# A change to a kernel

A Trainium2 kernel in raw Bass. Each change is traced through the code before it is run; then its result is given, and at the end why.

## The inputs

From the reference program:

~~~python
D_MODEL = 1024
BATCH = 1
SEQ = 512
DEPTH = 2
DEC_BATCH = 1
DEC_SEQ = 64
PAST_LEN = 256
CHUNK = 64
MLA_HEADS = 8
MLA_Q_RANK = 384
MLA_KV_RANK = 256
MLA_NOPE = 64
MLA_ROPE = 32
MLA_V = 64
MLA_SCALE = (MLA_NOPE + MLA_ROPE) ** -0.5
RET_HEADS = 4
RET_DK = 64
RET_DV = 128
BAND_HEADS = 8
BAND_HD = 64
BAND_PREV_CHUNKS = 8
BAND_WINDOW = BAND_PREV_CHUNKS * CHUNK
MAX_REL = 128
MEM_LEN = 256
MEM_HEADS = 4
MEM_HD = 128
D_FF = 4 * D_MODEL
N_BRANCH = 3
ROPE_THETA = 10000.0
EPS = 1e-6
Q_BLOCK = 128
NEG_INF = -1e30
IN_SIZES = (MLA_Q_RANK, MLA_KV_RANK, MLA_ROPE,
            RET_HEADS * RET_DK, RET_HEADS * RET_DK, RET_HEADS * RET_DV, RET_HEADS * RET_DV,
            BAND_HEADS * BAND_HD, BAND_HEADS * BAND_HD, BAND_HEADS * BAND_HD,
            N_BRANCH * D_MODEL)
IN_WIDTH = sum(IN_SIZES)
kernel_name = 'hybrid_mla_retention_band_stream_step'
~~~

The reference program's inputs, by name, type and shape:

~~~text
x_prompt: float32 [1, 512, 1024]
x_sample: float32 [1, 64, 1024]
cache_mla_ckv: float32 [2, 1, 256, 256]
cache_mla_kpe: float32 [2, 1, 256, 32]
state_ret: float32 [2, 1, 4, 64, 128]
cache_band_k: float32 [2, 1, 256, 8, 64]
cache_band_v: float32 [2, 1, 256, 8, 64]
cache_mem_k: float32 [2, 1, 256, 4, 128]
cache_mem_v: float32 [2, 1, 256, 4, 128]
mem_prompt: float32 [1, 256, 1024]
g_pre_mix: float32 [2, 1024]
w_in: float32 [2, 1024, 6816]
g_mla_q: float32 [2, 384]
w_mla_uq: float32 [2, 384, 8, 96]
g_mla_kv: float32 [2, 256]
w_mla_ukv: float32 [2, 256, 8, 128]
g_ret_gn: float32 [2, 512]
band_rel_bias: float32 [2, 8, 257]
w_br_a: float32 [2, 512, 1024]
w_br_b: float32 [2, 512, 1024]
w_br_c: float32 [2, 512, 1024]
b_gate: float32 [2, 3072]
w_out: float32 [2, 1024, 1024]
g_post_mix: float32 [2, 1024]
g_pre_mem: float32 [2, 1024]
g_mem: float32 [2, 1024]
w_mem_q: float32 [2, 1024, 4, 128]
w_mem_k: float32 [2, 1024, 4, 128]
w_mem_v: float32 [2, 1024, 4, 128]
w_mem_o: float32 [2, 4, 128, 1024]
g_post_mem: float32 [2, 1024]
g_pre_ff: float32 [2, 1024]
w_up: float32 [2, 1024, 4096]
w_down: float32 [2, 4096, 1024]
g_post_ff: float32 [2, 1024]
~~~

## The kernel

This version passes the check below. Parts that the changes do not touch are left out, as marked.

~~~python
from contextlib import ExitStack
import numpy as np
import concourse.bass as bass
from concourse import mybir
F32 = mybir.dt.float32
F32R = mybir.dt.float32r
ALU = mybir.AluOpType
ACT = mybir.ActivationFunctionType
AX_X = mybir.AxisListType.X
P = 128
DEPTH = 2
D = 1024
SEQ, DEC, PAST, MEM = 512, 64, 256, 256
NT = SEQ + DEC
HALF = NT // 2
KEYS = NT + PAST
KT = D // P
MLA_HEADS, NOPE, ROPE, MLA_V = 8, 64, 32, 64
QK = NOPE + ROPE
MASKS = 4
QR, CR = 384 // P, 256 // P
RET_HEADS, RET_DK, RET_DV = 4, 64, 128
BAND_HEADS, BAND_HD = 8, 64
MEM_HEADS, MEM_HD = 4, 128
# ... lines 25 to 56 left out
Q_TILES = [(i * P, (0, (i + 1) * P), [(j * P, j) for j in range(i + 1)]) for i in range(SEQ // P)]
Q_TILES.append((NT - P, (SEQ, DEC + PAST), [(DEC, 4), (DEC + P, 5), (0, 6)]))
MEM_TILES = [(i * P, (0, MEM), [(0, 0), (P, 1)]) for i in range(SEQ // P)]
MEM_TILES.append((NT - P, (MEM, MEM), [(0, 2), (P, 3)]))
NQ = len(Q_TILES)
# ... lines 62 to 71 left out
        for step, off in enumerate(offsets):
# ... lines 73 to 75 left out
PLAN_MLA = plan(MLA_HEADS, NQ, (-1, 0, 1, 2))
PLAN_BAND = plan(BAND_HEADS // 2, 2 * NQ, (2, 5, 7, 7))
# ... lines 78 to 83 left out
FEED_MLA = feed(MLA_HEADS, NQ, [(-1, 0), (-1, 1), (-1, 2), (0, 0), (0, 1), (0, 2), (1, 0), (2, 2)])
# ... lines 85 to 89 left out
    for step, off in enumerate(steps):
# ... lines 91 to 93 left out
PLAN_MEM = plan(MEM_HEADS, NQ, (0, 1, 2, 0))
# ... lines 95 to 98 left out
HALVES = [(0, HALF, 0), (512, HALF, HALF)]
# ... lines 100 to 105 left out
SQUARES = 4 * KT + 3 + QR + CR
STORES = 2 + 2 * 2 + 2 * (BAND_HEADS // 2) + 2 * MEM_HEADS
LAYER_LOADS = 7
RET_LOADS = 2
DVE_PHASES = 4
AHEAD = dict(sq=KT, ask=KT, rounded=KT, done=1)
def build(nc, x_in, mem_in, w_in, ckv_in, kpe_in, state_in, bandk_in, bandv_in, memk_in, memv_in,
          bias_in, gain_in, gain_x_in, const_in, rope_in, mask_in, y_out, ckv_out, kpe_out, retp_out, rets_out,
          bandk_out, bandv_out, memk_out, memv_out):
    with ExitStack() as ctx:
# ... lines 116 to 119 left out
        def sem(name):
            return ctx.enter_context(nc.semaphore(name))
        def tiles(ap, k):
            return ap.rearrange("p (k n) -> p k n", k=k)
        x_sb = sb("x", KT * NT)
        m_sb = sb("m", KT * NT)
        tmp_sb = sb("tmp", 2 * NT)
        rstd = sb("rstd", NT)
# ... lines 128 to 140 left out
        raw = sb("raw", RAW * D)
        w_hi = sb("w_hi", RING * D, F32R)
        w_lo = sb("w_lo", RING * D, F32R)
        arena = sb("arena", 3 * KT * NT + 2 * QR * NT + 2 * CR * KEYS, F32R)
        X, M = tiles(x_sb[:, :], KT), tiles(m_sb[:, :], KT)
        TMP, Q, K = tiles(tmp_sb[:, :], 2), tiles(q_sb[:, :], 2), tiles(k_sb[:, :], 2)
# ... lines 147 to 155 left out
        UPD = tiles(prob_sb[:, 0:2 * NT], 2)
# ... lines 157 to 177 left out
        scores_ps = bank("scores", 2)
# ... lines 179 to 189 left out
        def g_col(name, i):
            if name == "next":
                return gain_x[:, i:i + 1]
            return gain[:, GAINS[name] + i:GAINS[name] + i + 1]
        IDENT = cst("ident", 0, P)
        ONES = cst("ones", 0, P)
        raw_loaded = [sem(f"raw_loaded{i}") for i in range(RAW)]
        hi_done, lo_done = sem("hi_done"), sem("lo_done")
        job_done, job_free, gate_done = sem("job_done"), sem("job_free"), sem("gate_done")
        sq_ready, sq_used = sem("sq_ready"), sem("sq_used")
        act_asked, act_done = sem("act_asked"), sem("act_done")
        ready = sem("ready")
        out_rounded = sem("out_rounded")
        rounded = sem("rounded")
        score_done, negmax, exp_done, probs = sem("score_done"), sem("negmax"), sem("exp_done"), sem("probs")
        turn_done, turned, out_done, out_free = sem("turn_done"), sem("turned"), sem("out_done"), sem("out_free")
        x_loaded, c_loaded = [sem(f"x_loaded{i}") for i in range(KT // 2)], sem("c_loaded")
        layer_loaded, r_loaded = sem("layer_loaded"), sem("r_loaded")
        kv_loaded = [sem(f"kv_loaded{i}") for i in range(2)]
        b_loaded = [sem(f"b_loaded{i}") for i in range(2)]
        mem_loaded = [sem(f"mem_loaded{i}") for i in range(2)]
        mem_split, gain_x_loaded = sem("mem_split"), sem("gain_x_loaded")
# ... lines 212 to 217 stand in the diff
        block = ctx.enter_context(nc.Block())
        @block.tensor
        def _(pe):
# ... lines 221 to 224 left out
            def add_squares(k, kt, pieces=HALVES):
                for po, nn, so in pieces:
                    mm = pe.matmul(scores_ps[:, po:po + nn], ONES, SQ[:, k % 2, so:so + nn],
                                   start=(k == 0), stop=(k == kt - 1))
                mm.then_inc(sq_used, 1)
            for l in range(DEPTH):
# ... lines 231 to 240 left out
                def evicted(but=0):
                    pe.wait_ge(job_free, l * JOBS + at["job"] + n["job"] - but + 2)
# ... lines 243 to 252 left out
                def stat(k, kt, pieces=HALVES):
                    n["sq"] += 1
                    pe.wait_ge(sq_ready, l * SQUARES + n["sq"])
                    add_squares(k, kt, pieces)
                def stat_m():
# ... lines 258 to 261 left out
                    pe.wait_ge(sq_ready, l * SQUARES + n["sq"])
# ... lines 263 to 265 left out
                def project(*args, **kw):
                    for _ in project_by_k(*args, **kw):
                        pass
                def project_by_k(s, kt, hl, at_col=0, step=P, m=P, pieces=HALVES, each_ready=0, stats=False,
                                 each_split=False, amid=None, aside=False):
                    ps = slot_aside() if aside else slot()
                    for k in range(kt):
                        if k:
                            yield
# ... lines 275 to 282 left out
                        c = at_col + k * step
                        for w, x in ((WHI, hl[0]), (WHI, hl[1]), (WLO, hl[0])):
                            for po, nn, so in pieces:
                                mm = pe.matmul(ps[0:m, po:po + nn], w[:, s, c:c + m], x[:, k, so:so + nn],
                                               start=(k == 0 and w is WHI and x is hl[0]),
                                               stop=(k == kt - 1 and w is WLO))
                    mm.then_inc(job_done, 1)
                def project_pair():
                    jobs = [(unit(), slot()) for _ in range(2)]
                    for k in range(KT):
                        stat(k, KT)
                        wait_ready()
                        for s, ps in jobs:
                            for w, x in ((WHI, U_HL[0]), (WHI, U_HL[1]), (WLO, U_HL[0])):
                                for po, nn, so in HALVES:
                                    mm = pe.matmul(ps[:, po:po + nn], w[:, s, k * P:(k + 1) * P], x[:, k, so:so + nn],
                                                   start=(k == 0 and w is WHI and x is U_HL[0]),
                                                   stop=(k == KT - 1 and w is WLO))
                            if k == KT - 1:
                                mm.then_inc(job_done, 1)
                def plain(lhsT, rhs, m=P, pieces=HALVES):
                    ps = slot()
                    for po, nn, so in pieces:
                        mm = pe.matmul(ps[0:m, po:po + nn], lhsT, rhs[:, so:so + nn], start=True, stop=True)
                    mm.then_inc(job_done, 1)
                def turn_values(toks, but=0):
                    evicted(but)
# ... lines 310 to 314 left out
                def scores(i, head):
                    t0, (c, w), _ = head["tiles"][i]
                    rows = head["rows"]
                    it = n["item"]
                    s = it % 2
                    pe.wait_ge(exp_done, l * ITEMS + it + 1)
                    pe.matmul(score_ps[s][:, 0:w], head["q"][0:rows, t0:t0 + P], K[0:rows, head["k"], c:c + w],
                              start=True, stop=True).then_inc(score_done, 1)
                    n["item"] += 1
                def turn(it, i, head):
                    pe.wait_ge(probs, l * ITEMS + it + 1)
                    pe.wait_ge(turned, l * ITEMS + it + 1)
                    for j, (c, _) in enumerate(head["tiles"][i][2]):
                        mm = pe.transpose(turn_ps[:, j * P:(j + 1) * P], PROB[:, it % 3, c:c + P], IDENT)
                    mm.then_inc(turn_done, 1)
                def weigh(it, i, head):
# ... lines 331 to 333 left out
                    for j, (_, t) in enumerate(kts):
                        mm = pe.matmul(out_ps[:, 0:P], V[:, head["vs"], t, :], probT[:, j * P:(j + 1) * P],
                                       start=(j == 0), stop=(j == len(kts) - 1))
                    mm.then_inc(out_done, 1)
                def gates():
# ... lines 339 to 351 stand in the diff
                        for g in places.get((j, gap), ()):
                            next(groups[g], None)
# ... lines 354 to 362 stand in the diff
                                evicted(but=1)
                                values_job = n["job"]
                            scores(flat[j + 2][1], flat[j + 2][0])
                        fill(j, 0)
                        if j and (j - 1) % per_group == 0:
                            pe.wait_ge(job_free, l * JOBS + values_job + 2)
                        if j:
                            weigh(base + j - 1, flat[j - 1][1], flat[j - 1][0])
                        fill(j, 1)
                        if j < len(flat):
                            turn(base + j, flat[j][1], flat[j][0])
                        fill(j, 2)
                def attend(heads, steps, when):
                    flat = [(h, i) for h in heads for i in range(NQ)]
                    base = n["item"]
                    groups = [steps(g) for g in range(1 + max(g for w in when.values() for g, _ in w))]
                    for g, step in when[-1]:
                        groups[g][step]()
                    evicted()
                    for h, i in flat[:2]:
                        scores(i, h)
                    per_group = len(flat) // len(groups)
                    for j in range(len(flat) + 1):
                        if j + 2 < len(flat):
                            if (j + 2) % per_group == 0:
                                evicted(but=1)
                                values_job = n["job"]
                            scores(flat[j + 2][1], flat[j + 2][0])
                        if j > 1 and (j - 1) % per_group == 0:
                            pe.wait_ge(job_free, l * JOBS + values_job + 2)
                        if j:
                            weigh(base + j - 1, flat[j - 1][1], flat[j - 1][0])
                        if j < len(flat):
                            turn(base + j, flat[j][1], flat[j][0])
                        for g, step in when.get(j, ()):
                            groups[g][step]()
# ... lines 399 to 412 left out
                def latent_stats(*which):
                    def add():
                        for k, kt in which:
                            stat(k, kt)
                    return add
# ... lines 418 to 421 left out
                def pieces_mla(h):
                    s = unit()
                    past = dict(at_col=QR * P, pieces=[(0, PAST, NT)])
                    if h == 0:
                        wait_ready()
                        yield from project_by_k(s, CR, CKV_HL, **past)
                        for k in range(CR):
                            stat(k, CR)
                        wait_ready()
# ... lines 431 to 436 stand in the diff
                        yield from project_by_k(s, CR, CKV_HL, **past)
                        yield
                        yield from project_by_k(s, QR, ZQ_HL)
# ... lines 440 to 446 stand in the diff
                project(unit(), KT, U_HL)
                for p in range(RET_HEADS // 2):
                    project(unit(), KT, U_HL)
                    evicted(but=1)
# ... lines 451 to 453 left out
                    evicted(but=1)
# ... lines 455 to 458 left out
                    for j in range(2):
                        r0, r1 = j * RET_DK, (j + 1) * RET_DK
                        turn_values(chunks, but=4)
# ... lines 462 to 466 left out
                        evicted(but=1)
# ... lines 468 to 484 left out
                        evicted()
# ... lines 486 to 489 left out
                for _ in range(2):
                    project(unit(), KT, U_HL)
                branch(wait_ready, ahead=4)
                def pieces_band(p):
# ... lines 494 to 499 stand in the diff
                         for h in range(BAND_HEADS)]
                attend_fed(heads, pieces_band, FEED_BAND)
                def memory_stats(e2):
# ... lines 503 to 507 left out
                def steps_mem(h):
# ... lines 509 to 515 left out
                    def keys():
                        project(unit(), KT, MEM_HL, pieces=[(0, MEM, 0)], amid=None if h else stat_m)
                    def values_t():
                        project(unit(), KT, MEM_HL, pieces=[(0, MEM, 0)], aside=(h == 1))
                    def values():
                        c = h % 2 * MEM
                        turn_values([(c, P, 0), (c + P, P, 1)], but=int(h == 0))
                    return [keys, values_t, values, query]
                heads = [dict(q=Q[:, h % 2], k=h % 2, rows=P, tiles=MEM_TILES, vs=h % 2)
                         for h in range(MEM_HEADS)]
                for h, step in MEM_FIRST:
                    steps_mem(h)[step]()
                attend(heads, steps_mem, PLAN_MEM)
# ... lines 529 to 550 left out
                chunk()
                stat_m()
                if n["job"] % 2:
                    plain(IDENT, ONES, pieces=[(0, P, 0)])
# ... lines 555 to 563 stand in the diff
            def lo(g, u):
                pool.wait_ge(hi_done, g + 1)
                nc.gpsimd.tensor_tensor(WLO[:, u % RING, :], RAWS[:, u % RAW, :], WHI[:, u % RING, :].bitcast(F32),
                                        ALU.subtract).then_inc(lo_done, 1)
            with pool.Fori(0, DEPTH * UNITS, RING) as g:
                for j in range(RING):
                    lo(g + j, j)
            for j in range(LEAD - 1):
                lo(DEPTH * UNITS + j, j)
        @block.scalar
        def _(act):
# ... lines 575 to 592 left out
            def round_hi(dst, src, name, i):
                return act.activation(dst, src, ACT.Copy, scale=g_col(name, i))
            for k in range(KT):
                act.wait_ge(act_asked, k + 1)
                round_hi(U_HL[0][:, k], X[:, k], "next", k).then_inc(rounded, 1)
                act.wait_ge(sq_used, k + 1)
                act.activation(SQ[:, k % 2], X[:, k], ACT.Square).then_inc(sq_ready, 1)
# ... lines 600 to 605 left out
            root_of_sum(rstd[:, :], D)
            for l in range(DEPTH):
# ... lines 608 to 620 left out
                def evicted():
                    act.wait_ge(job_free, l * JOBS + at["job"] + n["job"] + 2)
                def square(k, src, w=NT):
                    act.wait_ge(sq_used, l * SQUARES + n["sq"] + 1)
                    n["sq"] += 1
                    act.activation(SQ[:, k % 2, 0:w], src, ACT.Square).then_inc(sq_ready, 1)
                def root_of(dst, features, w=NT):
                    act.wait_ge(sq_used, l * SQUARES + n["sq"] + 2)
                    root_of_sum(dst, features, w)
                def prepare_x(name):
                    for k in range(KT):
                        asked()
                        round_hi(U_HL[0][:, k], X[:, k], name, k).then_inc(rounded, 1)
                        square(k, X[:, k])
# ... lines 635 to 637 left out
                def exps(i, head):
                    it = n["item"]
                    s = it % 2
                    w = head["tiles"][i][1][1]
                    act.wait_ge(negmax, l * ITEMS + it + 1)
                    src = PROB[:, it % 3, 0:w] if head["bias"] else score_ps[s][:, 0:w]
                    act.activation(PROB[:, it % 3, 0:w], src, ACT.Exp, bias=small[:, s * 4 + 1:s * 4 + 2],
                                   accum_out=small[:, s * 4 + 2:s * 4 + 3]).then_inc(exp_done, 1)
                    n["item"] += 1
# ... lines 647 to 649 left out
                    w = len(kts) * P
                    act.activation(probT[:, 0:w], turn_ps[:, 0:w], ACT.Copy).then_inc(turned, 1)
                def round_output(it, i, head):
                    t0, t1, c0 = out_tokens(head["tiles"], i)
# ... lines 654 to 665 stand in the diff
                        if j:
                            round_output(base + j - 1, flat[j - 1][1], flat[j - 1][0])
                        if j < len(flat):
                            copy_turned(base + j, flat[j][1], flat[j][0])
                        for g, step in when.get(j, ()):
                            steps(g)[step]()
                def round_merged(k):
                    for j in range(2):
                        ins = act.activation(U_HL[0][:, k + j], M[:, k + j], ACT.Copy)
                    ins.then_inc(rounded, 1)
                def branch(b, after=None, ahead=0):
                    first = n["job"] - ahead
                    for e in range(KT):
                        gate = GATES_EARLY[e] if b == 1 and e < ahead else TMP[:, e % 2]
                        if e >= ahead:
                            place()
                            n["job"] += 1
                            evicted()
                        else:
                            act.wait_ge(job_free, l * JOBS + first + e + 1 + 2)
                        act.activation(gate, gate, ACT.Sigmoid,
                                       bias=g_col("b_gate", b * KT + e)).then_inc(gate_done, 1)
# ... lines 688 to 696 left out
                def latent(i):
# ... lines 698 to 705 left out
                    if k == kt - 1:
                        ins.then_inc(rounded, 1)
                        root_of((rstd2 if i < QR else rstd_c)[:, :], kt * P)
# ... lines 709 to 714 left out
                def count(jobs, places=0):
                    def step():
                        for _ in range(places):
                            place()
                        n["job"] += jobs
                    return step
                def steps_mla(h):
# ... lines 722 to 724 left out
                heads = [dict(tiles=Q_TILES, bias=False, o=(h // 2, h % 2 * 64, h % 2 * 64 + 64)) for h in range(MLA_HEADS)]
                attend(heads, steps_mla, PLAN_MLA)
# ... lines 727 to 732 left out
                for p in range(RET_HEADS // 2):
                    placed(2)
                    placed()
                    evicted()
# ... lines 737 to 752 left out
                def steps_band(p):
# ... lines 754 to 756 left out
                heads = [dict(tiles=Q_TILES, bias=True, o=(h // 2, h % 2 * 64, h % 2 * 64 + 64)) for h in range(BAND_HEADS)]
                attend(heads, steps_band, PLAN_BAND)
# ... lines 759 to 767 left out
                root_of(rstd_m[:, :], D, MEM)
                evicted()
# ... lines 770 to 773 left out
                evicted()
                square(KT - 1, M[:, KT - 1])
                root_of(rstd[:, :], D)
                def steps_mem(h):
                    return [count(1, 1), count(1, 1), count(1), both if h == 0 else count(1, 1)]
                def both():
                    for _ in range(2):
                        place()
                        n["job"] += 1
                heads = [dict(tiles=MEM_TILES, bias=False, o=(h, 0, P)) for h in range(MEM_HEADS)]
                for h, step in MEM_FIRST:
# ... lines 785 to 791 stand in the diff
                evicted()
                square(KT - 1, M[:, KT - 1])
                root_of(rstd[:, :], D)
                prepare_x("pre_ff")
                root_of(rstd[:, :], D)
# ... lines 797 to 808 left out
                evicted()
                square(KT - 1, M[:, KT - 1])
                root_of(rstd[:, :], D)
# ... lines 812 to 820 stand in the diff
        def _(dve):
            v = nc.vector
            dve.sem_inc(job_free, 2)
            dve.sem_inc(out_free, 1)
            dve.sem_inc(phase_done, 1)
# ... lines 826 to 828 left out
            dve.drain()
# ... lines 830 to 834 left out
            for k in range(KT):
                dve.wait_ge(rounded, k + 1)
                v.scalar_tensor_tensor(out=U_HL[1][:, k], in0=X[:, k], scalar=g_col("next", k),
                                       in1=U_HL[0][:, k].bitcast(F32), op0=ALU.mult, op1=ALU.subtract)\
                    .then_inc(ready, 1)
            for l in range(DEPTH):
# ... lines 841 to 858 left out
                def split(src, hi, lo):
                    v.tensor_copy(hi, src)
                    dve.drain()
# ... lines 862 to 865 left out
                def scale_job(dst, aside=False):
                    s = job(aside)
                    free(v.tensor_tensor(halves(dst), job_halves(s), halves(rstd[:, :]), ALU.mult))
                def store(ins=None):
                    n["store"] += 1
                    dve.drain()
                    dve.sem_inc(store_asked, 1)
                def wait_stores():
                    dve.wait_ge(stored, (l * STORES + n["store"]) * 16)
                def lows(tiles_of, name, hl, k0, k1):
                    n["rounded"] += 1
                    dve.wait_ge(rounded, l * ROUNDS + n["rounded"])
                    for k in range(k0, k1):
                        if name:
                            ins = v.scalar_tensor_tensor(out=hl[1][:, k], in0=tiles_of(k), scalar=g_col(name, k),
# ... lines 881 to 884 left out
                def invert(ap):
                    wait_act()
                    v.reciprocal(ap, ap)
                    dve.drain()
                def add_square(k):
                    if k < KT - 1:
                        dve.drain()
                        dst = rstd2[:, :] if k else SUM
                        ins = v.tensor_tensor(dst, M[:, k], M[:, k], ALU.mult)
                        if k:
                            dve.drain()
# ... lines 896 to 901 stand in the diff
                                               in1=rstd[:, :], op0=ALU.mult, op1=ALU.mult)
                    def low(k):
                        is_ready(lows(lambda i: X[:, i], following, U_HL, k, k + 1))
                    invert(rstd[:, :])
                    for step in between.get(-1, ()):
                        step()
                    normed(0)
                    for k in range(KT):
                        dve.drain()
                        ask(v.tensor_tensor(X[:, k], X[:, k], UPD[:, k % 2], ALU.add))
# ... lines 912 to 915 left out
                        for step in between.get(k, ()):
                            step()
                    low(KT - 1)
                def maxima(i, head):
# ... lines 920 to 924 left out
                    if head["bias"] is not None:
# ... lines 926 to 929 left out
                        for a, b, x in parts:
                            v.scalar_tensor_tensor(out=PROB[:, it % 3, a:b], in0=score_ps[s][:, a:b], scalar=BAND_HD ** -0.5,
                                                   in1=BIAS[:, h % 2, x:x + b - a], op0=ALU.mult, op1=ALU.add)
                        dve.drain()
# ... lines 934 to 937 left out
                def normalise(it, i, head):
# ... lines 939 to 942 left out
                    dve.drain()
                    v.tensor_scalar(PROB[:, it % 3, 0:w], PROB[:, it % 3, 0:w], small[:, s * 4 + 3:s * 4 + 4], None,
                                    ALU.mult).then_inc(probs, 1)
                def split_output(it, i, head):
                    t0, t1, c0 = out_tokens(head["tiles"], i)
                    ot, o0, o1 = head["o"]
# ... lines 949 to 961 stand in the diff
                        if j:
                            for g, step in when.get(j - 1, ()):
                                steps(g)[step]()
                        if j + 2 < len(flat):
                            maxima(flat[j + 2][1], flat[j + 2][0])
                        if j:
                            split_output(base + j - 1, flat[j - 1][1], flat[j - 1][0])
                def merged(k):
                    is_ready(lows(lambda i: M[:, i], None, U_HL, k, k + 2))
                def branch(first, after=None, ahead=0, last=False, early=()):
                    for e in range(KT):
# ... lines 973 to 983 left out
                        if first:
                            free(v.tensor_tensor(halves(M[:, e]), job_halves(s), halves(gate), ALU.mult))
                        else:
                            v.tensor_tensor(halves(gate), job_halves(s), halves(gate), ALU.mult)
                            dve.drain()
                            free(v.tensor_tensor(M[:, e], M[:, e], gate, ALU.add))
                        if e % 2:
                            dve.drain()
                            if after:
                                after(e // 2)
                invert(rstd[:, :])
# ... lines 995 to 998 left out
                dve.drain()
                v.tensor_tensor(RTMP[NOPE:QK, :], TMP[QK:P, 0], SIN[QK:P, :], ALU.mult)
                v.tensor_tensor(TMP[NOPE:QK, 0], TMP[NOPE:QK, 0], COS[NOPE:QK, :], ALU.mult)
                dve.drain()
                for b in range(2):
                    v.tensor_tensor(K[NOPE:QK, b, 0:NT], TMP[NOPE:QK, 0], RTMP[NOPE:QK, :], ALU.add)
# ... lines 1005 to 1008 left out
                invert(rstd2[:, :])
# ... lines 1010 to 1013 left out
                dve.drain()
                is_ready(lows(lambda k: CKV[:, k, 0:NT], "mla_kv", tuple(t[:, :, 0:NT] for t in CKV_HL), 0, CR))
                def store_latents():
                    for k in range(CR):
                        v.scalar_tensor_tensor(out=CKV[:, k, 0:NT], in0=CKV[:, k, 0:NT], scalar=g_col("mla_kv", k),
# ... lines 1019 to 1023 left out
                def steps_mla(h):
# ... lines 1025 to 1027 left out
                    def queries():
                        if h == 0:
                            invert(rstd_c[:, :])
# ... lines 1031 to 1037 left out
                        dve.drain()
                        free(v.tensor_tensor(Q[NOPE:QK, b], Q[NOPE:QK, b], RTMP[NOPE:QK, :], ALU.add))
# ... lines 1040 to 1053 left out
                        v.tensor_copy(V[:, b, 0:4, o:o + MLA_V], tiles(job_ps[s][:, 0:512], 4)[:, :, NOPE:P])
                        v.tensor_copy(V[:, b, 4:6, o:o + MLA_V], tiles(job_ps[s][:, 512:768], 2)[:, :, NOPE:P])
                        free(v.tensor_copy(V[0:DEC, b, 6, o:o + MLA_V], job_ps[s][0:DEC, 768 + NOPE:768 + P]))
                    steps = [new_keys_values, past_keys_values, queries, values]
# ... lines 1058 to 1064 stand in the diff
                branch(True, ahead=2)
                dve.wait_ge(r_loaded, (l + 1) * 16 * RET_LOADS)
                v.memset(V[DEC:P, 0, 4, :], 0.0)
                v.memset(prob_sb[DEC:P, 512:512 + DEC], 0.0)
                scale_job(Q[:, 0])
                scale_job(K[:, 0, 0:NT])
                def norm_head(h):
                    invert(rstd2[:, :])
                    v.scalar_tensor_tensor(out=RO, in0=RO, scalar=g_col("ret_gn", h), in1=rstd2[:, :],
                                           op0=ALU.mult, op1=ALU.mult)
                    dve.drain()
                def finish(h):
                    v.tensor_tensor(RO, RO, RET_GATE[h % 2], ALU.mult)
                    dve.drain()
# ... lines 1079 to 1082 left out
                    dve.drain()
# ... lines 1084 to 1087 left out
                for p in range(RET_HEADS // 2):
# ... lines 1089 to 1091 left out
                    dve.drain()
# ... lines 1093 to 1095 left out
                    dve.drain()
                    free(v.tensor_tensor(Q[:, 0], Q[:, 0], RTMP, ALU.add))
                    dve.drain()
# ... lines 1099 to 1105 left out
                    dve.drain()
                    v.tensor_tensor(K[:, 0, 0:NT], K[:, 0, 0:NT], RTMP, ALU.add)
                    dve.drain()
                    free(v.tensor_scalar(K[:, 0, 0:NT], K[:, 0, 0:NT], RET_DK ** -0.5, None, ALU.mult))
                    if p:
                        dve.drain()
# ... lines 1112 to 1123 left out
                    for j in range(2):
# ... lines 1125 to 1140 left out
                        for t in range(1, 4):
                            dve.drain()
                            v.scalar_tensor_tensor(out=ST[r0:r1, t, :], in0=ST[r0:r1, t - 1, :], scalar=gp,
                                                   in1=job_ps[s][r0:r1, t * P:(t + 1) * P], op0=ALU.mult, op1=ALU.add)
                        free(v.scalar_tensor_tensor(out=ST[r0:r1, 5, :], in0=ST[r0:r1, 4, :], scalar=gs,
                                                    in1=job_ps[s][r0:r1, 512:512 + P], op0=ALU.mult, op1=ALU.add))
# ... lines 1147 to 1159 left out
                        dve.drain()
                        s = job()
                        free(v.scalar_tensor_tensor(out=halves(RO), in0=job_halves(s), scalar=-1.0 / RET_DV,
                                                    in1=halves(RO), op0=ALU.mult, op1=ALU.add))
                        dve.drain()
                        is_ready(v.tensor_tensor(rstd2[:, :], RO, RO, ALU.mult))
                        silu(h)
                        dve.drain()
# ... lines 1168 to 1174 left out
                        free(v.tensor_scalar(halves(rstd2[:, :]), job_halves(s), 1.0 / RET_DV, EPS, ALU.mult, ALU.add))
                        dve.drain()
# ... lines 1177 to 1185 left out
                dve.sem_inc(phase_done, 1)
# ... lines 1187 to 1193 left out
                def steps_band(p):
# ... lines 1195 to 1198 left out
                    def queries():
                        s = job()
                        e = BAND_HD
                        v.tensor_tensor(halves(Q_EVEN[0:e, b]), job_halves(s, 0, e), halves(rstd[0:e, :]), ALU.mult)
                        free(v.tensor_tensor(halves(Q_ODD[e:P, b]), job_halves(s, e, P), halves(rstd[e:P, :]), ALU.mult))
# ... lines 1204 to 1208 left out
                        v.tensor_copy(V[:, b, 0:4, :], tiles(job_ps[s][:, 0:512], 4))
                        free(v.tensor_copy(V[0:DEC, b, 6, :], job_ps[s][0:DEC, 768:768 + P]))
                        store()
                        store()
# ... lines 1213 to 1219 stand in the diff
                def memory(e2):
                    lows(lambda i: MEM_RAW[:, i % 4], "mem", MEM_HL, 2 * e2, 2 * e2 + 2).then_inc(mem_split, 1)
                branch(False, memory, ahead=2, last=True)
                merged(4)
                merged(6)
                invert(rstd_m[:, :])
                for k in range(KT):
                    copy_job(M[:, k])
                    add_square(k)
                def steps_mem(h):
# ... lines 1230 to 1243 left out
                    def queries():
                        for c in range(2) if h == 0 else (b,):
                            s = job()
                            free(v.scalar_tensor_tensor(out=halves(Q[:, c]), in0=job_halves(s), scalar=MEM_HD ** -0.5,
                                                        in1=halves(rstd[:, :]), op0=ALU.mult, op1=ALU.mult))
                    return [keys, values_t, values, queries]
                heads = [dict(tiles=MEM_TILES, bias=None, o=(h, 0, P)) for h in range(MEM_HEADS)]
                first = [steps_mem(h)[step] for h, step in MEM_FIRST]
                first[0]()
                update_x("post_mix", "pre_mem", {-1: first[1:3], 0: first[3:]})
                invert(rstd[:, :])
                attend(heads, steps_mem, PLAN_MEM)
                wait_stores()
                for k in range(KT):
                    copy_job(M[:, k])
                    add_square(k)
                update_x("post_mem", "pre_ff")
                invert(rstd[:, :])
                def chunk(first=False, last=False):
                    def half(e):
                        return UPD[:, 0] if first and e == 2 else TMP[:, e % 2]
                    def relu(e):
                        s = job(aside=(first and e == 2))
                        free(v.scalar_tensor_tensor(out=halves(half(e)), in0=job_halves(s), scalar=0.0,
                                                    in1=halves(rstd[:, :]), op0=ALU.max, op1=ALU.mult))
# ... lines 1269 to 1271 left out
                    for e in range(KT):
                        if not first or e > 2:
                            relu(e)
                        dve.drain()
                        v.tensor_tensor(half(e), half(e), half(e), ALU.mult)
                        dve.drain()
                        split(half(e), H_HL[0][:, e], H_HL[1][:, e]).then_inc(h_split, 1)
                    for e in range(KT):
                        if first:
                            copy_job(M[:, e])
                        else:
                            s = job()
                            free(v.tensor_tensor(halves(M[:, e]), job_halves(s), halves(M[:, e]), ALU.add))
                        if last:
                            add_square(e)
                    dve.drain()
# ... lines 1288 to 1292 left out
                n["job"] += (FF_CHUNKS - 3) * 2 * KT
                chunk(last=True)
                if n["job"] % 2:
                    s = job()
# ... lines 1297 to 1302 stand in the diff
                counted(**n)
        @block.sync
        def _(sp):
            sp.dma_start(gain_x[:, :], gain_x_in[0]).then_inc(gain_x_loaded, 16)
            for i in range(KT // 2):
                sp.dma_start(x_sb[:, 2 * i * NT:2 * (i + 1) * NT], x_in[:, 2 * i * NT:2 * (i + 1) * NT])\
                    .then_inc(x_loaded[i], 16)
                if i == 0:
                    sp.dma_start(const[:, :], const_in).then_inc(c_loaded, 16)
            for l in range(DEPTH):
                n = dict(store=0)
                def store(dst, src):
                    n["store"] += 1
                    sp.wait_ge(store_asked, l * STORES + n["store"])
                    sp.dma_start(dst, src).then_inc(stored, 16)
                sp.wait_ge(phase_done, l * DVE_PHASES + 1)
                sp.dma_start(gain[:, :], gain_in[bass.ds(l, 1)].rearrange("a p n -> p (a n)")).then_inc(layer_loaded, 16)
                sp.dma_start(cs_sb[:, :], rope_in[0]).then_inc(layer_loaded, 16)
                sp.dma_start(CKV[:, :, NT:KEYS], ckv_in[bass.ds(l, 1)].rearrange("a p k n -> p (a k) n"))\
                    .then_inc(layer_loaded, 16)
                for b in range(2):
                    sp.dma_start(K[QK:QK + MASKS, b, :], mask_in).then_inc(layer_loaded, 16)
                    sp.dma_start(K[NOPE:QK, b, NT:KEYS], kpe_in[bass.ds(l, 1)].rearrange("a p n -> p (a n)"))\
# ... lines 1326 to 1328 left out
                sp.wait_ge(phase_done, l * DVE_PHASES + 2)
                sp.dma_start(cs_sb[:, :], rope_in[1]).then_inc(r_loaded, 16)
                sp.dma_start(probT[:, 0:2 * P], state_in[bass.ds(l, 1)].rearrange("a p h n -> p (a h n)"))\
                    .then_inc(r_loaded, 16)
                sp.dma_start(gain_x[:, :], gain_x_in[bass.ds(l + 1, 1)].rearrange("a p n -> p (a n)"))\
# ... lines 1334 to 1337 left out
                sp.wait_ge(phase_done, l * DVE_PHASES + 3)
                def load_bias(h):
                    sp.dma_start(BIAS[:, h % 2], bias_in[bass.ds(l, 1), h].rearrange("a p n -> p (a n)"))\
                        .then_inc(b_loaded[h % 2], 16)
                def load_band(p):
                    sp.dma_start(K[:, p % 2, NT:KEYS], bandk_in[bass.ds(l, 1), p].rearrange("a p n -> p (a n)"))\
                        .then_inc(kv_loaded[p % 2], 16)
                    sp.dma_start(V[:, p % 2, 4:6, :], bandv_in[bass.ds(l, 1), p].rearrange("a p t n -> p (a t) n"))\
# ... lines 1346 to 1349 left out
                for p in range(BAND_HEADS // 2):
                    store(bandk_out[bass.ds(l, 1), p].rearrange("a p n -> p (a n)"), K[:, p % 2, 0:NT])
                    store(bandv_out[bass.ds(l, 1), p].rearrange("a p n -> p (a n)"), vT[:, 0:NT])
                    for h in (2 * p, 2 * p + 1):
                        if h + 2 < BAND_HEADS:
                            sp.wait_ge(out_free, l * ITEMS + I_BAND + (h + 1) * NQ + 1)
# ... lines 1356 to 1358 left out
                def load_mem(h):
                    sp.dma_start(K[:, h % 2, MEM:2 * MEM], memk_in[bass.ds(l, 1), h].rearrange("a p n -> p (a n)"))\
                        .then_inc(kv_loaded[h % 2], 16)
                    sp.dma_start(V[:, h % 2, 2:4, :], memv_in[bass.ds(l, 1), h].rearrange("a p t n -> p (a t) n"))\
                        .then_inc(kv_loaded[h % 2], 16)
                sp.wait_ge(phase_done, l * DVE_PHASES + 4)
                for i in range(2):
                    load_mem(i)
                for i in range(KT // 2):
                    if i >= 2:
                        sp.wait_ge(mem_split, l * (KT // 2) + i - 1)
                    sp.dma_start(MEM_RAW[:, i % 2 * 2:i % 2 * 2 + 2], mem_in[:, 2 * i:2 * i + 2]).then_inc(mem_loaded[i % 2], 16)
                for h in range(MEM_HEADS):
                    store(memk_out[bass.ds(l, 1), h].rearrange("a p n -> p (a n)"), K[:, h % 2, 0:MEM])
                    store(memv_out[bass.ds(l, 1), h].rearrange("a p n -> p (a n)"), vT[:, h % 2 * MEM:(h % 2 + 1) * MEM])
# ... lines 1374 to 1382 stand in the diff
    assert all(v - want[k] in (0, AHEAD.get(k, 0)) for k, v in n.items()), n
def constants():
    c = np.zeros((P, NCONST), np.float32)
    def put(name, a):
# ... lines 1387 to 1430 left out
def kernel(**inputs):
# ... lines 1432 to 1439 left out
    def add(*parts):
        u = np.concatenate(parts, 1)
        units.append(np.pad(u, ((0, 0), (0, D - u.shape[1]))))
# ... lines 1443 to 1447 left out
    for l in range(DEPTH):
        w = a["w_in"][l]
        cols = lambda c: w_tile(w[:, c:c + P])
        def branch(b, wb, ahead=0):
            for e in range(ahead):
                add(cols(zg + b * D + e * P))
            for e in range(0, KT, 2):
                if e >= ahead:
                    add(cols(zg + b * D + e * P))
                    add(cols(zg + b * D + (e + 1) * P))
                add(w_tile(wb[:, e * P:(e + 1) * P]), w_tile(wb[:, (e + 1) * P:(e + 2) * P]))
        pe_w = w[:, zpe:zpe + ROPE]
        add(w_tile(np.concatenate([np.zeros((D, NOPE), np.float32), pe_w, swapped(pe_w)], 1)))
        for i in range(QR):
            add(cols(zq + i * P))
        for i in range(CR):
            add(cols(zkv + i * P))
        for h in range(MLA_HEADS):
            uq = a["w_mla_uq"][l][:, h]
            add(w_tile(np.concatenate([uq, swapped(uq[:, NOPE:])], 1)), w_tile(a["w_mla_ukv"][l][:, h]))
        branch(0, a["w_br_a"][l])
        for p in range(2):
            add(cols(rq + p * P))
# ... lines 1471 to 1492 left out
        for _ in range(SPARE):
            units.append(np.zeros((P, D), np.float32))
        assert len(units) == (l + 1) * UNITS
    for _ in range(LEAD):
# ... lines 1497 to 1544 left out
~~~

## The check

Each version is built for the chip and then run in the instruction-level simulator with its race detector on. The run must end, and the outputs must be finite and agree with the reference within bounds. A version can fail by a data race, a semaphore race, a deadlock, NaN or inf, wrong values, a read of memory that it has not written, or a refusal by the build. The simulator fills memory that was never written with NaN and refuses most reads of bytes that still belong to an earlier tile.

## Change 1, to the kernel above

~~~diff
--- before.py
+++ after.py
@@ -212,6 +212,7 @@
         store_asked, stored = sem("store_asked"), sem("stored")
         phase_done = sem("phase_done")
         h_split = sem("h_split")
+        y_ready = sem("y_ready")
         settled = [sem(f"settled_{e}") for e in ("pe", "dve")]
         def counts(*names):
             return {k: AHEAD.get(k, 0) for k in names}
@@ -339,13 +340,16 @@
                     for _ in range(2):
                         yield from project_by_k(unit(), KT, U_HL)
                         yield
-                def attend_fed(heads, pieces, places, begun=0):
+                def attend_fed(heads, pieces, places):
                     flat = [(h, i) for h in heads for i in range(NQ)]
                     base = n["item"]
                     last = max(g for gs in places.values() for g in gs)
                     per_group = len(flat) // last
-                    for _ in pieces(0):
-                        pass
+                    for keys_made in pieces(0):
+                        if keys_made is not None:
+                            evicted(but=keys_made)
+                            for h, i in flat[:2]:
+                                scores(i, h)
                     values_job = n["job"]
                     groups = {g: pieces(g) if g < last else gates() for gs in places.values() for g in gs}
                     def fill(j, gap):
@@ -354,9 +358,6 @@
                     for j in (-2, -1):
                         for gap in range(3):
                             fill(j, gap)
-                    evicted(but=begun + 1)
-                    for h, i in flat[:2]:
-                        scores(i, h)
                     for j in range(len(flat) + 1):
                         if j + 2 < len(flat):
                             if (j + 2) % per_group == 0:
@@ -431,6 +432,7 @@
                         yield from project_by_k(s, QR, ZQ_HL)
                         wait_ready()
                         yield from project_by_k(s, CR, CKV_HL, at_col=QR * P)
+                        yield 0
                     else:
                         yield from project_by_k(s, CR, CKV_HL, at_col=QR * P)
                         yield
@@ -440,7 +442,7 @@
                         yield
                     turn_values(V_TOKENS + [(NT, P, 4), (NT + P, P, 5), (SEQ, P, 6)], but=min(h, 1))
                 heads = [dict(q=Q[:, h % 2], k=h % 2, rows=QK + MASKS, tiles=Q_TILES, vs=h % 2) for h in range(MLA_HEADS)]
-                attend_fed(heads, pieces_mla, FEED_MLA, begun=1)
+                attend_fed(heads, pieces_mla, FEED_MLA)
                 branch(last_output_split, ahead=2)
                 chunks = V_TOKENS + [(SEQ, DEC, 4)]
                 project(unit(), KT, U_HL)
@@ -494,6 +496,8 @@
                     for _ in range(3):
                         yield from project_by_k(unit(), KT, U_HL)
                         yield
+                    if p == 0:
+                        yield 1
                     turn_values(V_TOKENS + [(SEQ, P, 6)])
                     pe.wait_ge(kv_loaded[p % 2], (l * 4 + p // 2 + 1) * 32)
                 heads = [dict(q=(Q_EVEN, Q_ODD)[h % 2][:, h // 2 % 2], k=h // 2 % 2, rows=P, tiles=Q_TILES, vs=h // 2 % 2)
@@ -555,9 +559,6 @@
                 for _ in range(SPARE):
                     unit()
                 counted(**n)
-            for k in range(KT):
-                pe.wait_ge(sq_ready, DEPTH * SQUARES + k + 1)
-                add_squares(k, KT)
         @block.gpsimd
         def _(pool):
             pool.sem_inc(lo_done, 2)
@@ -654,12 +655,16 @@
                     ot, o0, o1 = head["o"]
                     act.wait_ge(out_done, l * ITEMS + it + 2)
                     act.activation(O_HL[0][o0:o1, ot, t0:t1], out_ps[o0:o1, c0:P], ACT.Copy).then_inc(out_rounded, 1)
-                def attend(heads, steps, when):
+                def attend(heads, steps, when, fed=True):
                     flat = [(h, i) for h in heads for i in range(NQ)]
                     base = n["item"]
+                    late = [(g, step) for g, step in when[-1] if g and fed]
                     for g, step in when[-1]:
+                        if (g, step) not in late:
+                            steps(g)[step]()
+                    exps(0, flat[0][0])
+                    for g, step in late:
                         steps(g)[step]()
-                    exps(0, flat[0][0])
                     for j in range(len(flat) + 1):
                         if j + 1 < len(flat):
                             exps(flat[j + 1][1], flat[j + 1][0])
@@ -785,7 +790,7 @@
                     steps_mem(h)[step]()
                 prepare_x("pre_mem")
                 root_of(rstd[:, :], D)
-                attend(heads, steps_mem, PLAN_MEM)
+                attend(heads, steps_mem, PLAN_MEM, fed=False)
                 for e in range(KT // 2):
                     place()
                     n["job"] += 2
@@ -812,9 +817,10 @@
                 n["job"] += n["job"] % 2
                 for _ in range(SPARE):
                     place()
-                prepare_x("next")
-                root_of(rstd[:, :], D)
-                counted(**n)
+                if l < DEPTH - 1:
+                    prepare_x("next")
+                    root_of(rstd[:, :], D)
+                    counted(**n)
             for s in range(RAW):
                 act.wait_ge(raw_loaded[s], (DEPTH * UNITS + LEAD) // RAW * 16)
         @block.vector
@@ -896,6 +902,13 @@
                             ins = v.tensor_tensor(SUM, SUM, rstd2[:, :], ALU.add)
                         if k == KT - 2:
                             is_ready(ins)
+                def update_last(name):
+                    invert(rstd[:, :])
+                    for k in range(KT):
+                        v.scalar_tensor_tensor(out=UPD[:, k % 2], in0=M[:, k], scalar=g_col(name, k),
+                                               in1=rstd[:, :], op0=ALU.mult, op1=ALU.mult)
+                        dve.drain()
+                        v.tensor_tensor(X[:, k], X[:, k], UPD[:, k % 2], ALU.add).then_inc(y_ready, 1)
                 def update_x(name, following, between={}):
                     def normed(k):
                         v.scalar_tensor_tensor(out=UPD[:, k % 2], in0=M[:, k], scalar=g_col(name, k),
@@ -949,13 +962,17 @@
                     dve.wait_ge(out_rounded, l * ITEMS + it + 1)
                     v.tensor_tensor(O_HL[1][o0:o1, ot, t0:t1], out_ps[o0:o1, c0:P],
                                     O_HL[0][o0:o1, ot, t0:t1].bitcast(F32), ALU.subtract).then_inc(out_free, 1)
-                def attend(heads, steps, when):
+                def attend(heads, steps, when, values_step=None):
                     flat = [(h, i) for h in heads for i in range(NQ)]
                     base = n["item"]
+                    late = [(g, step) for g, step in when[-1] if values_step and (g or step == values_step)]
                     for g, step in when[-1]:
-                        steps(g)[step]()
+                        if (g, step) not in late:
+                            steps(g)[step]()
                     for h, i in flat[:2]:
                         maxima(i, h)
+                    for g, step in late:
+                        steps(g)[step]()
                     for j in range(len(flat) + 1):
                         if j < len(flat):
                             normalise(base + j, flat[j][1], flat[j][0])
@@ -1058,7 +1075,7 @@
                     return [steps[i] for i in (1, 2, 0, 3)] if h == 0 else steps
                 heads = [dict(tiles=Q_TILES, bias=None,
                               o=(h // 2, h % 2 * 64, h % 2 * 64 + 64)) for h in range(MLA_HEADS)]
-                attend(heads, steps_mla, PLAN_MLA)
+                attend(heads, steps_mla, PLAN_MLA, values_step=3)
                 dve.drain()
                 wait_stores()
                 dve.sem_inc(phase_done, 1)
@@ -1213,7 +1230,7 @@
                     return [queries, keys, lambda: scale_job(vT[:, 0:NT]), values]
                 heads = [dict(tiles=Q_TILES, bias=h, o=(h // 2, h % 2 * 64, h % 2 * 64 + 64))
                          for h in range(BAND_HEADS)]
-                attend(heads, steps_band, PLAN_BAND)
+                attend(heads, steps_band, PLAN_BAND, values_step=3)
                 dve.drain()
                 wait_stores()
                 dve.sem_inc(phase_done, 1)
@@ -1297,6 +1314,9 @@
                     free(v.tensor_copy(small[:, 14:15], job_ps[s][:, 0:1]))
                 dve.wait_ge(gain_x_loaded, (l + 2) * 16)
                 dve.sem_inc(settled[1], 1)
+                if l == DEPTH - 1:
+                    update_last("post_ff")
+                    continue
                 update_x("post_ff", "next")
                 dve.drain()
                 dve.sem_inc(phase_done, 1)
@@ -1374,9 +1394,11 @@
                     if h + 2 < MEM_HEADS:
                         sp.wait_ge(out_free, l * ITEMS + I_MEM + (h + 1) * NQ + 1)
                         load_mem(h + 2)
-            sp.wait_ge(phase_done, DEPTH * DVE_PHASES + 1)
-            sp.dma_start(y_out, x_sb[:, :]).then_inc(stored, 16)
-            sp.wait_ge(stored, (DEPTH * STORES + 1) * 16)
+            for i in range(KT // 2):
+                sp.wait_ge(y_ready, 2 * i + 2)
+                sp.dma_start(y_out[:, 2 * i * NT:2 * (i + 1) * NT], x_sb[:, 2 * i * NT:2 * (i + 1) * NT])\
+                    .then_inc(stored, 16)
+            sp.wait_ge(stored, (DEPTH * STORES + KT // 2) * 16)
 def counted(**n):
     want = dict(job=JOBS, unit=UNITS, gate=GATES, ready=READY, ask=REQS, item=ITEMS, done=ROOTS,
                 store=STORES, sq=SQUARES, rounded=ROUNDS)
~~~

### Trace

1. Hunks in order.
- Semaphore `y_ready` is added.
- PE `attend_fed`: `pieces(0)` may yield a number, at which point `evicted(but=...)` and the first two `scores` run. The later block with `begun` goes.
- `pieces_mla` yields 0 after the new keys and values project, for h=0.
- `begun=1` is dropped from the MLA call.
- `pieces_band` yields 1 after its three projects, for p=0.
- The PE tail of KT `add_squares` is removed.
- ACT `attend`: `exps(0)` moves ahead of the g>0 steps at -1, and `fed=False` is passed for memory.
- ACT `prepare_x("next")`, its root and `counted` are skipped in the last layer.
- DVE gains `update_last`, which touches UPD, X, M, rstd and `y_ready`.
- DVE `attend`: the first two `maxima` move ahead of the values step and g>0 steps, with `values_step=3` for MLA and band.
- DVE last layer calls `update_last` and `continue`.
- SP: one y store becomes KT//2 = 4 stores.

2. Does the generator protocol issue `scores` exactly once? The loop is `for keys_made in pieces(0): if keys_made is not None`. Bare `yield` and the yields of `project_by_k` give None. MLA h=0 gives one 0; `0 is not None` is true, so zero is not lost. Band p=0 gives one 1. For g≥1, `fill` uses `next(groups[g], None)` and ignores values; h≥1 and p≥1 never yield numbers. `scores` takes `it = n["item"]`, so items base and base+1 come first as before, and the main loop starts at `flat[j + 2]`.

3. Does MLA `evicted(but=0)` cover Q and K? Job order for h=0 on PE: past (1), query (2), new keys (3), then `yield 0`. With but=0 the wait asks that all three be freed. DVE runs `[steps[i] for i in (1, 2, 0, 3)]`: past, queries, new, values, so the three frees precede `maxima`. The old wait, but=2 with the values job and two group-1 jobs added, named these three and the values job. Q, and K in columns 0:NT and NT:KEYS, are thus written before the score matmuls. The mask rows of K come by DMA under `layer_loaded`; its wait is in left-out lines, and the new point still depends on DVE's frees of the three jobs.

4. Does an early score overwrite a statistic? `add_squares` writes `scores_ps`, and ACT's root reads it. The last statistics before the yield are `stat(k, CR)`, k=0,1. DVE `queries()` for h=0 begins with `invert(rstd_c)`, which does `wait_act()`, so its free follows ACT's root. Job 2's free is inside the three, so PE passes only after that read. Closed by the `evicted(but=0)` wait.

5. Band: three projects (queries, keys, transposed values), then but=1 asks for two frees, queries and keys. The old point also covered the values copy in vT, which `scores` does not read. `pe.wait_ge(kv_loaded...)` now comes after these scores. Are past keys read? Items 0 and 1 are `Q_TILES[0]` and `[1]`, ranges (0,128) and (0,256), inside K[:, 0:NT] with NT=576. Past columns start at 576 and belong to tile 4, i.e. item base+4, issued later in the main loop after the wait. No read of unloaded bytes.

6. Does the bias read of an early `maxima` precede its load? The `b_loaded` wait is in left-out lines; every later head needs one in its own bias path too, so nothing printed moves it past the read. PROB[it%3] for base and base+1 is written after `score_done` for that item. PE matmuls complete in program order as the TensorE page of the Trainium skill states, so earlier PE readers of prob_sb have finished.

7. Can the new order deadlock? MLA start:
- PE: jobs 1–3, scores 0 and 1, turn_values, fills -2 and -1.
- DVE: past, queries, new, maxima 0 and 1, values, g1 steps.
- ACT: g0 counts and places, exps(0), g1 counts and places, exps(1).

PE's scores wait on frees that DVE gives first. DVE's maxima wait on scores already issued, not on turn_values. exps(0) waits on the first maximum. The g1 place comes after exps(0), and PE starts g1 only in fills after both scores. The wait in `scores`, `exp_done >= l*ITEMS + it + 1`, needs no exp of this phase for its first two items: the old code issued both scores before either exp as well. For band, the third project's place is a g0 place, which ACT makes before exps(0). No cycle.

8. Is `late` the right set? For DVE, `g or step == values_step`: step 3 is `values` in both lists, also in MLA's permuted h=0 list. Relative order inside early and late is kept, and values still precedes g1, as PE has turn_values before fills. ACT's late is `g` only; its g0 values count touches no weights. Memory: `values_step` is None and `fed=False`, so both lists are empty and the order is unchanged.

9. Weigh: at j=1 `job_free >= l*JOBS + values_job + 2` with `values_job = n["job"]` after `pieces(0)`, so it still includes turn_values. V is ready.

10. `update_last`. `invert(rstd)` waits on ACT, takes the reciprocal and drains. Trip k=0: UPD[0] written, drain, X[0] += UPD[0], `y_ready` 1. k=1 uses UPD[1]. k=2 writes UPD[0]: the drain in trip 1 stands after trip 0's add, so its read is over. k=7: UPD[1], `y_ready` 8. M was finished before `chunk`'s closing drain. All operands are SBUF from partition 0, legal for VectorE. ACT's last reads of X, in `prepare_x("pre_ff")`, are long consumed.

11. SP: i=0 waits 2 and stores x_sb columns 0:2·NT, tiles 0 and 1; i=3 waits 8 and stores tiles 6 and 7. The increment sits on the add itself and only DVE raises `y_ready`, so each value names a definite pair. The end wait is (DEPTH·STORES + 4)·16, every store's total. DVE's last `wait_stores` precedes `update_last`, so y increments cannot satisfy it early. The DMA page of the Trainium skill warns of intermediate counts; only the full total is awaited here.

12. Removed waits: with ACT's last `prepare_x("next")` gone, its KT squares do not exist, so PE's tail had to go; no count remains for either. `update_x` asks go together with their ACT consumer, and its `ready` increments go too. The final `phase_done` loses its one SP waiter. `continue` skips DVE's final `counted`, and ACT's sits under the same `if`. PE's `counted` stays, and its in-layer counts do not change. `gain_x_loaded` and `settled` keep their lines before the branch.

13. No fault was found. The riskiest new access is the first MLA score into `scores_ps` after the latent statistics; it closes on `evicted(but=0)` behind `invert(rstd_c)`. Next is the band score ahead of `kv_loaded`, closed by the tile ranges. The left-out bias and place lines leave some doubt. The forecast is a pass.

Verdict before the run: it passes the check (chance of passing: 84 in 100).

### Result

The version passed the check. It also gave the right result on a Trainium2 chip.

## Why change 1 passed

A near version deadlocked:

~~~text
DeadlockException: Deadlock detected!
simulate(): machine quiescent with 12 timeline(s) still parked — deadlock:
  Core 0: PE waits for DVE, DVE waits for PE.
  The program has branches, so an instruction said to be still to come may never run.
  Core 0: PE is stuck at I-5616 (EventSemaphore, just before kernel.py:322): job_free (Sem105) is 160 and must be >= 161. DVE I-22722 (TensorTensor, kernel.py:1255) would add 1, but comes 2 instructions after I-22718, where DVE is stuck; 289 more instructions would add to it.
[cut]
~~~

From that version to this one:

~~~diff
--- before.py
+++ after.py
@@ -656,14 +656,14 @@
                     act.wait_ge(out_done, l * ITEMS + it + 2)
                     act.activation(O_HL[0][o0:o1, ot, t0:t1], out_ps[o0:o1, c0:P], ACT.Copy).then_inc(out_rounded, 1)
-                def attend(heads, steps, when):
+                def attend(heads, steps, when, fed=True):
                     flat = [(h, i) for h in heads for i in range(NQ)]
                     base = n["item"]
+                    late = [(g, step) for g, step in when[-1] if g and fed]
                     for g, step in when[-1]:
-                        if g == 0:
+                        if (g, step) not in late:
                             steps(g)[step]()
                     exps(0, flat[0][0])
-                    for g, step in when[-1]:
-                        if g:
-                            steps(g)[step]()
+                    for g, step in late:
+                        steps(g)[step]()
                     for j in range(len(flat) + 1):
                         if j + 1 < len(flat):
@@ -791,5 +791,5 @@
                 prepare_x("pre_mem")
                 root_of(rstd[:, :], D)
-                attend(heads, steps_mem, PLAN_MEM)
+                attend(heads, steps_mem, PLAN_MEM, fed=False)
                 for e in range(KT // 2):
                     place()
@@ -966,5 +966,5 @@
                     flat = [(h, i) for h in heads for i in range(NQ)]
                     base = n["item"]
-                    late = [(g, step) for g, step in when[-1] if g or step == values_step]
+                    late = [(g, step) for g, step in when[-1] if values_step and (g or step == values_step)]
                     for g, step in when[-1]:
                         if (g, step) not in late:
~~~

The easiest break was memory attention. PE's ordinary `attend` runs every `when[-1]` step, calls `evicted()`, and only then issues `for h, i in flat[:2]: scores(i, h)`. `evicted()` waits for every job so far to be freed, jobs of later groups included. DVE must therefore free all of them before its first `maxima`.

The passing version keeps that with `late = [(g, step) for g, step in when[-1] if values_step and (g or step == values_step)]`. The memory call gives no `values_step`, so `late` is empty and the old order stands. MLA and band may defer, because `attend_fed` issues the two scores inside `pieces(0)`, after a wait that covers no job later than those the scores need.

The near version lacked `values_step and`, so memory's steps with nonzero `g` moved behind `maxima`. It also lacked ACT's `fed=False`, which moved ACT's counts for those steps behind `exps(0)`, but the message names only PE and DVE. Its message fits: PE is stuck with `job_free` at 160, needing 161, likely at `evicted()` before the first score. DVE I-22722, a TensorTensor, would add the 1 but comes after I-22718, likely the score wait in `maxima`. The `-1` entry of `PLAN_MEM` is not printed; the one missing free implies a later-group job at -1. The rule, from the code: a consumer must not defer a step behind a wait for something that the producer issues only after waiting for that step.

The trace in hindsight. Step 8 decided it: with `values_step` None the memory order is unchanged, which is exactly what the near version lost. It did not say why memory must keep that order, namely PE's `evicted()` before both scores, and step 13 ranked other places as riskier. The waits of steps 3 and 5 recount correctly: three frees for MLA, two for band. Steps 3, 6, 7 and 8 leaned on left-out lines (the mask-load and bias waits, the plans, ACT's step bodies). The pass settles in the simulator the doubts over bias, places and weights; the chip result was right as well.

To carry over. When one engine's steps are deferred past its first wait in a routine shared by several phases, check for each caller whether the partner engine still waits for those steps before it produces what that first wait needs.
